# Index-score dot products split into two 64-row TensorE tiles per head pair

A Trainium2 kernel in raw Bass, reviewed for correctness before it was run.

## The reference

~~~python
import math
import jax, jax.numpy as jnp
from jax import lax
import numpy as np
D_MODEL = 2048
BATCH = 1
SEQ = 256
DEPTH = 1
N_HEADS = 8
HEAD_DIM = 128
ATTN_DIM = N_HEADS * HEAD_DIM
IDX_HEADS = 16
IDX_DIM = 64
TOPK_MAX = 256
Q_BLOCK = 128
NUM_BUCKETS = 32
MAX_DISTANCE = 128
CONV_CH = 1024
CONV_WIDTH = 31
D_FF = 5632
FFN_RES_WEIGHT = 0.5
EPS = 1e-6
IN_SPLITS = (ATTN_DIM,
             ATTN_DIM,
             ATTN_DIM,
             IDX_HEADS * IDX_DIM,
             IDX_DIM,
             IDX_HEADS,
             2 * CONV_CH,
             2 * D_MODEL)
IN_DIM = int(sum(IN_SPLITS))
IN_OFFSETS = tuple(int(o) for o in np.cumsum(IN_SPLITS)[:-1])
kernel_name = "hybrid_dsa_conformer_gated_macaron"
def rmsnorm(x, g):
    xf = x.astype(jnp.float32)
    y = xf * lax.rsqrt(jnp.mean(xf * xf, axis=-1, keepdims=True) + EPS)
    return (y * g.astype(jnp.float32)).astype(x.dtype)
def layernorm(x, g, b):
    xf = x.astype(jnp.float32)
    mu = jnp.mean(xf, axis=-1, keepdims=True)
    var = jnp.mean(jnp.square(xf - mu), axis=-1, keepdims=True)
    y = (xf - mu) * lax.rsqrt(var + EPS)
    return (y * g.astype(jnp.float32) + b.astype(jnp.float32)).astype(x.dtype)
def swiglu(x, wg, wu, wd):
    return (jax.nn.silu(x @ wg) * (x @ wu)) @ wd
def t5_bucket(dist):
    max_exact = NUM_BUCKETS // 2
    n = jnp.maximum(dist, 0)
    nf = jnp.maximum(n, max_exact).astype(jnp.float32)
    large = max_exact + (jnp.log(nf / max_exact) / math.log(MAX_DISTANCE / max_exact)
                         * (NUM_BUCKETS - max_exact)).astype(jnp.int32)
    large = jnp.minimum(large, NUM_BUCKETS - 1)
    return jnp.where(n < max_exact, n, large)
def dsa_attention(q, k, v, q_idx, k_idx, w_idx, rel_bias):
    B, S = q.shape[0], q.shape[1]
    topk = min(TOPK_MAX, S // 4)
    nb = S // Q_BLOCK
    s_pos = jnp.arange(S, dtype=jnp.int32)
    k_idx_f = k_idx.astype(jnp.float32)
    bias_tab = rel_bias.astype(jnp.float32)
    scale = HEAD_DIM ** -0.5
    def to_blocks(a):
        return jnp.moveaxis(a.reshape((B, nb, Q_BLOCK) + a.shape[2:]), 1, 0)
    def block_fn(args):
        qb, qib, wb, t0 = args
        t_pos = t0 + jnp.arange(Q_BLOCK, dtype=jnp.int32)
        dots = jnp.einsum('bthd,bsd->bths', qib.astype(jnp.float32), k_idx_f) * (IDX_DIM ** -0.5)
        score = jnp.einsum('bths,bth->bts', jax.nn.relu(dots), wb.astype(jnp.float32))
        causal = s_pos[None, :] <= t_pos[:, None]
        score = jnp.where(causal[None], score, -jnp.inf)
        _, sel = lax.top_k(score, topk)
        valid = sel <= t_pos[None, :, None]
        k_sel = jax.vmap(lambda kk, ii: kk[ii])(k, sel)
        v_sel = jax.vmap(lambda vv, ii: vv[ii])(v, sel)
        logits = jnp.einsum('bthd,btkhd->bthk', qb.astype(jnp.float32),
                            k_sel.astype(jnp.float32)) * scale
        bias = bias_tab[t5_bucket(t_pos[None, :, None] - sel)]
        logits = logits + jnp.moveaxis(bias, 3, 2)
        logits = jnp.where(valid[:, :, None, :], logits, -jnp.inf)
        p = jax.nn.softmax(logits, axis=-1)
        out = jnp.einsum('bthk,btkhd->bthd', p, v_sel.astype(jnp.float32))
        return out.astype(v.dtype)
    starts = jnp.arange(nb, dtype=jnp.int32) * Q_BLOCK
    out = lax.map(block_fn, (to_blocks(q), to_blocks(q_idx), to_blocks(w_idx), starts))
    return jnp.moveaxis(out, 0, 1).reshape(B, S, ATTN_DIM)
def conv_module(glu_in, dw, dw_b, ln_g, ln_b, w_pw2):
    a, gate = jnp.split(glu_in, 2, axis=-1)
    h = a * jax.nn.sigmoid(gate)
    h = lax.conv_general_dilated(h, dw[:, None, :].astype(h.dtype), window_strides=(1,),
                                 padding=[(CONV_WIDTH - 1, 0)],
                                 dimension_numbers=('NWC', 'WIO', 'NWC'),
                                 feature_group_count=CONV_CH) + dw_b
    h = jax.nn.silu(layernorm(h, ln_g, ln_b))
    return h @ w_pw2
def setup_inputs(seed: int = 0) -> dict:
    key = jax.random.key(seed)
    ks = iter(jax.random.split(key, 32))
    f32 = jnp.float32
    def w(shape, fan_in):
        return jax.random.normal(next(ks), (DEPTH,) + shape, f32) * fan_in ** -0.5
    def gain(n):
        return 1.0 + 0.05 * jax.random.normal(next(ks), (DEPTH, n), f32)
    def small(n, s=0.02):
        return s * jax.random.normal(next(ks), (DEPTH, n), f32)
    x = jax.random.normal(next(ks), (BATCH, SEQ, D_MODEL), f32)
    rel_bias = 0.5 * jax.random.normal(next(ks), (NUM_BUCKETS, N_HEADS), f32)
    return {
        "x": x,
        "rel_bias": rel_bias,
        "ffn1_pre_g": gain(D_MODEL),
        "ffn1_wg": w((D_MODEL, D_FF), D_MODEL),
        "ffn1_wu": w((D_MODEL, D_FF), D_MODEL),
        "ffn1_wd": w((D_FF, D_MODEL), D_FF),
        "ffn1_post_g": gain(D_MODEL),
        "mix_pre_g": gain(D_MODEL),
        "w_in": w((D_MODEL, IN_DIM), D_MODEL),
        "b_gate": small(2 * D_MODEL, 0.1),
        "w_o": w((ATTN_DIM, D_MODEL), ATTN_DIM),
        "conv_dw": w((CONV_WIDTH, CONV_CH), CONV_WIDTH),
        "conv_dw_b": small(CONV_CH),
        "conv_ln_g": gain(CONV_CH),
        "conv_ln_b": small(CONV_CH),
        "w_pw2": w((CONV_CH, D_MODEL), CONV_CH),
        "w_out": w((D_MODEL, D_MODEL), D_MODEL),
        "mix_post_g": gain(D_MODEL),
        "ffn2_pre_g": gain(D_MODEL),
        "ffn2_wg": w((D_MODEL, D_FF), D_MODEL),
        "ffn2_wu": w((D_MODEL, D_FF), D_MODEL),
        "ffn2_wd": w((D_FF, D_MODEL), D_FF),
        "ffn2_post_g": gain(D_MODEL),
    }
def reference(x, rel_bias, ffn1_pre_g, ffn1_wg, ffn1_wu, ffn1_wd, ffn1_post_g,
              mix_pre_g, w_in, b_gate, w_o, conv_dw, conv_dw_b, conv_ln_g, conv_ln_b,
              w_pw2, w_out, mix_post_g, ffn2_pre_g, ffn2_wg, ffn2_wu, ffn2_wd, ffn2_post_g):
    B, S, _ = x.shape
    h = x
    for l in range(DEPTH):
        f = swiglu(rmsnorm(h, ffn1_pre_g[l]), ffn1_wg[l], ffn1_wu[l], ffn1_wd[l])
        h = h + FFN_RES_WEIGHT * rmsnorm(f, ffn1_post_g[l])
        u = rmsnorm(h, mix_pre_g[l])
        proj = u @ w_in[l]
        q, k, v, qi, ki, wi, glu_in, gates = jnp.split(proj, IN_OFFSETS, axis=-1)
        q = q.reshape(B, S, N_HEADS, HEAD_DIM)
        k = k.reshape(B, S, N_HEADS, HEAD_DIM)
        v = v.reshape(B, S, N_HEADS, HEAD_DIM)
        qi = qi.reshape(B, S, IDX_HEADS, IDX_DIM)
        wi = wi * (IDX_HEADS ** -0.5)
        attn = dsa_attention(q, k, v, qi, ki, wi, rel_bias) @ w_o[l]
        conv = conv_module(glu_in, conv_dw[l], conv_dw_b[l], conv_ln_g[l],
                           conv_ln_b[l], w_pw2[l])
        g_attn, g_conv = jnp.split(jax.nn.sigmoid(gates + b_gate[l]), 2, axis=-1)
        mixed = (g_attn * attn + g_conv * conv) @ w_out[l]
        h = h + rmsnorm(mixed, mix_post_g[l])
        f = swiglu(rmsnorm(h, ffn2_pre_g[l]), ffn2_wg[l], ffn2_wu[l], ffn2_wd[l])
        h = h + FFN_RES_WEIGHT * rmsnorm(f, ffn2_post_g[l])
    return h
_drawn_inputs = setup_inputs
def setup_inputs(seed=0):
    import zlib
    import numpy as np
    out = dict(_drawn_inputs(seed))
    spreads = {}
    factors = {'conv_ln_b': 4.273, 'ffn2_post_g': 3.581}
    for name, (base, spread) in spreads.items():
        noise = np.random.default_rng([zlib.crc32(name.encode()), seed]).standard_normal(out[name].shape)
        drawn = base * np.exp(spread * noise) if base else spread * noise
        out[name] = __import__('jax').numpy.asarray(drawn.astype(out[name].dtype))
    for name, factor in factors.items():
        out[name] = (out[name] * factor).astype(out[name].dtype)
    return out
~~~

## The kernel before

This version passed the check below.

Parts that the change does not touch are left out, as marked.

~~~python
import numpy as np
import concourse.bass as bass
from concourse import mybir
from contextlib import ExitStack
P = 128
D = 2048
SEQ = 256
TT = SEQ // P
KT = D // P
FF = 5632
FT = FF // P
CW = 512
EPS = 1e-6
HEADS, HD = 8, 128
IH, IDIM = 16, 64
CONV = 1024
CT = CONV // P
TAPS = 31
PAD = TAPS - 1
TOPK = 64
BUCKETS = 32
RING = 4
SK = 2
BLK = D // CW
KB = CW // P
NH = 2 * BLK
HW = CW // 2
TILED = 3
WARM = 13
MASKED = -1.0e30
TAKEN = -3.0e30
SPAN = 2 * P + P
RELS = 3 * P - 1
Q_AT, K_AT, V_AT, QI_AT = 0, 1024, 2048, 3072
KI_AT = 4096
GLU_AT = KI_AT + IDIM + IH
GATE_AT = GLU_AT + 2 * CONV
NSMALL = IDIM + IH
UP_CHUNKS = FF // CW
UP_SLABS = 2 * KT // SK
DOWN_SLABS = FT // SK
FFN_LEFT = [2, 2]
FFN_SLABS = UP_CHUNKS * UP_SLABS + BLK * DOWN_SLABS
# ... lines 44 to 59 left out
MIX, MIX_END, MIX_FREED = mix_chunks()
SEVEN = (1, 3, 5, 6)
SUMMED = UP_CHUNKS - 1
DOWN_SEVEN = (9, 11, 13, 15, 17, 19)
EXTRA = (5, 7)
SEVEN_OF = (DOWN_SEVEN, DOWN_SEVEN + EXTRA)
PLAIN = [q for q in range(DOWN_SLABS) if q not in SEVEN_OF[1]]
FRONT = PLAIN[:1] + [q for two in zip(PLAIN[1:], SEVEN_OF[1]) for q in two]
REST = [q for q in PLAIN if q not in FRONT]
HALF_SLABS = 2 * DOWN_SLABS
REST2, REST3 = HALF_SLABS + 2 * len(FRONT), HALF_SLABS + 2 * len(FRONT) + len(REST)
CONVERT = {0: (0,), 1: (1,), 2: (2,), 3: (3, 4), 4: (5,), 5: (6,), 6: (7,), 7: (8,), 8: (9,), 10: (10,)}
SEVENS = len(SEVEN) * SUMMED + len(SEVEN_OF[0]) + len(SEVEN_OF[1])
ASUMS = len(SEVEN) + len(DOWN_SEVEN)
COMBINES = SUMMED + 2
OUT_SEVEN = (1, 3, 5, 6)
OUT_SUMMED = SEVENS
OUT_COMBINED = 5 * COMBINES - 1
SCRATCH = 2048
DEEP = 2 * RING
UP_LOADS = UP_CHUNKS * UP_SLABS // DEEP
# ... lines 81 to 83 left out
Z_SUM, P_SUM, R_SUM = range(3)
def build(nc, x, rel_bias, f1_wg, f1_wu, f1_wd, f1_post, w_in, b_gate, w_o, conv_dw,
# ... lines 86 to 88 left out
    ALU, ACT, AX = mybir.AluOpType, mybir.ActivationFunctionType, mybir.AxisListType
    ctx = ExitStack()
    with ctx:
        at = [nc.sbuf_base + (-nc.sbuf_base) % 64]
        WORD = 2048
# ... lines 94 to 156 left out
        conv_out, o_cout = sb("conv_out", [P, CT, SEQ])
        qi_t, o_qi = sb("qi_t", [P, IH // 2, SEQ])
        ki_t, _ = sb("ki_t", [P, 2, SEQ])
        q_t, o_q = sb("q_t", [P, HEADS, SEQ])
        k_t, _ = sb("k_t", [P, HEADS, SEQ])
# ... lines 162 to 191 left out
        banks = ctx.enter_context(nc.psum_tensor("banks", [P, 8, CW], f32))
        acc = banks[:].rearrange("p (b t) n -> p b t n", t=TT)
        msc = banks[:, 4:8, :]
        blocks = msc.rearrange("p b (c t) -> p (b c) t", t=SEQ)
        def spare_blocks(group):
            return banks[:, 4 * group + M6:4 * group + M7 + 1, :].rearrange("p b (c t) -> p (b c) t", t=SEQ)
        kiwi = msc[0:NSMALL, 1, 0:SEQ]
        def block_tiles(block, a, b):
            return blocks[:, block, a * P:b * P].rearrange("p (t n) -> p t n", n=P)
# ... lines 201 to 204 left out
        def sem(name):
            return ctx.enter_context(nc.semaphore(name))
# ... lines 207 to 240 left out
        chan_summed = sem("chan_summed")
        dots_ready, relu_ready, score_added, score_masked, sel_ready, mask_ready = (
            sem("dots_ready"), sem("relu_ready"), sem("score_added"), sem("score_masked"),
            sem("sel_ready"), sem("mask_ready"))
        logit_psum, max_ready, exp_ready, prob_ready, pt_psum, pt_ready, pv_psum, athi_ready, atlo_ready = (
# ... lines 246 to 249 left out
        ROOT_OF_PHASE = [1, 2 + TT, 3 + 2 * TT]
# ... lines 251 to 256 left out
        PRE = [0, KT, 2 * KT]
        DWB, LNG, LNB = 3 * KT, 3 * KT + CT, 3 * KT + 2 * CT
        NVEC = 3 * KT + 3 * CT
# ... lines 260 to 262 left out
        LAST = [(FFN_SLABS, 1, BLK - 1), (MIX_END, MIX["out3"][2], BLK - 1), (MIX_END + FFN_SLABS, 1, BLK - 1)]
        LAST_ADDS = [(0, 2), (2, 4), (4, 6), (6, 7), (7, 8)]
        LEFT = [FFN_LEFT, MIX_FREED, [n + m for n, m in zip(MIX_FREED, FFN_LEFT)]]
# ... lines 266 to 298 left out
        def _(sp):
# ... lines 300 to 304 left out
            XT_BEFORE = {0: (0, 1), 1: (1, 2), 2: (2, 3), 3: (3, 5), 4: (5, 7), 5: (7, 8)}
            X_BEFORE = [9, 10, 11, 12]
# ... lines 307 to 312 left out
            def ffn(f):
                base = ffn_base[f]
                def up(it):
                    for j in range(UP_SLABS):
# ... lines 317 to 326 left out
                        if f and j == RING:
                            sp.wait_ge(mm_done, base)
                        load(j, w[:, k:k + SK, bass.ts(it, CW)], done, deep=True)
                def summed(c, group):
                    for j in range(UP_SLABS):
                        load(j, rows(w_up[f][j % 2])[:, j // 2 * SK:j // 2 * SK + SK, bass.ts(c, CW)],
                             base + UP_SLABS * c + j - DEEP + 1, deep=True)
                up(0)
                summed_chunks(sp.Fori, summed)
# ... lines 336 to 374 left out
        def _(pool):
# ... lines 376 to 389 left out
            def pair_sums(f):
                def one(c, group):
                    for q in SEVEN:
                        slab, full = raw_slot(2 * q + 1, True)
                        pool.wait_ge(full, 16 * loads_in_up(f, c, 2 * q + 1))
                        pool.dma_start(slab[:, 0:CW], rows(w_up[f][1])[:, 2 * q + 1, bass.ts(c, CW)],
# ... lines 396 to 454 left out
        def _(act):
# ... lines 456 to 543 left out
            def ffn(f):
                base, p = ffn_base[f], 2 * f
                def up0():
                    def hi_at(j):
                        hi(j, base + j - RING + 1, loads_in_up(f, 0, j), first=f == 0 and j < RING, deep=True)
                    start_phase(p, hi_at)
                    for j in range(8, 12):
# ... lines 551 to 581 left out
                def summed(c, group):
                    first = isinstance(c, int) and c == 1
                    def hi_at(j):
                        hi(j, base + UP_SLABS * c + j - RING + 1, loads_in_up(f, c, j), deep=True)
                    for q in range(UP_SLABS // 2):
                        seven = seven_before(f, c, SEVEN.index(q)) if q in SEVEN else None
# ... lines 588 to 709 left out
            def small_out(i):
                act.wait_ge(tr_psum, i + 1)
                for t in range(TT):
                    src = half(i)[:, 0, t * P:t * P + NSMALL]
                    for a in range(2):
                        nc.scalar.activation(ki_pad[:, t, a, IDIM * a:IDIM * (a + 1)], src[:, 0:IDIM], ACT.Copy,
                                             scale=stat[:, RSTD + t:RSTD + t + 1])
                    ins = nc.scalar.activation(small[:, t, :], src, ACT.Copy, scale=stat[:, RSTD + t:RSTD + t + 1])
# ... lines 718 to 727 left out
            span("a1", 0, 2)
            evict_tr(0, dwt[:], msc[:, 0, 0:CT * TAPS].rearrange("p (c w) -> p c w", w=TAPS))
            evict_tr(1, rel_rows[:], msc[0:HEADS, 2, 0:RELS])
            span("a1", 2, 4)
            produced("kiwi")
# ... lines 733 to 740 left out
            span("qk0", 0, 1)
            evict_tr(4, ki_t[:], half(4)[:, 0:2, :])
            span("qk0", 1, 4)
            sigmoid_glu(1)
# ... lines 745 to 748 left out
            to_nat("qk0", 6)
            dsts = [qi_t, qi_t, q_t, q_t, k_t, k_t]
            names = [f"qk{i}" for i in range(6)] + ["v0", "v1"]
            for i in range(6):
# ... lines 753 to 769 left out
            def relu(u):
                n = SEQ if u % 2 == 0 else P
                act.wait_ge(dots_ready, u + 1)
                if u >= 2:
                    act.wait_ge(score_added, 2 * (u - 1))
                nc.scalar.activation(relu_d[:, u % 2, 0:2 * n], msc[:, 2 + u % 2, 0:2 * n], ACT.Relu,
                                     scale=float(IDIM) ** -0.5).then_inc(relu_ready, 1)
            to_v(0)
            span("v1", 4, 8)
# ... lines 779 to 816 left out
            def attend(k):
                if 0 <= k - 2 < HEADS:
                    act.wait_ge(pt_psum, k - 1)
                    if k - 2 >= 2:
                        act.wait_ge(pv_psum, k - 3)
                    nc.scalar.activation(p_t[:, k % 2, :], msc[:, 2, 0:SPAN], ACT.Copy).then_inc(pt_ready, 1)
                if 0 <= k - 3 < HEADS:
                    act.wait_ge(pv_psum, k - 2)
                    nc.scalar.activation(attn_hi[:, k - 3, :], msc[:, 3, SEQ * ((k - 3) % 2):SEQ * ((k - 3) % 2) + SEQ],
                                         ACT.Copy).then_inc(athi_ready, 1)
            def exponentials(k):
# ... lines 828 to 888 left out
        def _(dve):
# ... lines 890 to 1016 left out
            def ffn(f):
# ... lines 1018 to 1064 left out
                def up_weight_sums(c, q, seven, opens):
# ... lines 1066 to 1068 left out
                    for n in 2 * q, 2 * q + 1:
                        slab, full = raw_slot(n, True)
                        dve.wait_ge(full, 16 * loads_in_up(f, c, n))
                        halves += slab[:, 0:CW], slab[:, CW:2 * CW]
# ... lines 1073 to 1075 left out
                    dve.wait_ge(wsum_ready, 4 * seven + 2)
                    sums_of_lower_rows(2 * q, True).then_inc(wsum_ready, 2)
                def weight_sums_lo(seven, low=wsum_lo):
                    dve.wait_ge(wsumhi_ready, seven + 1)
# ... lines 1080 to 1093 left out
                def summed(c, group):
                    first = isinstance(c, int) and c == 1
                    n0 = base + UP_SLABS * c
                    for q in range(UP_SLABS // 2):
# ... lines 1098 to 1104 left out
                        for j in 2 * q, 2 * q + 1:
                            lo(j, n0 + j + 1, deep=True)
                        if q == 6 and not first:
                            hidden(c - 1)
                        if q in SEVEN:
                            weight_sums_lo(seven)
                    combine(c, group)
                start_phase(p, lambda j: lo(j, base + j + 1, deep=True))
                for j in range(8, 16):
                    lo(j, base + j + 1, deep=True)
                    if j == (9 if p else 13):
                        row_factor(p)
# ... lines 1117 to 1252 left out
            def add_scores(u):
                t, n, at0 = (1, SEQ, 0) if u % 2 == 0 else (0, P, SEQ)
                dve.wait_ge(relu_ready, u + 1)
                for a, dst in ((0, score), (1, work)):
                    d, h = dst[:, at0:at0 + n], u // 2 * 2 + a
                    src, w = relu_d[:, u % 2, a * n:(a + 1) * n], small[:, t, IDIM + h:IDIM + h + 1]
                    if u < 2:
                        ins = nc.vector.tensor_scalar(d, src, w, None, ALU.mult)
# ... lines 1261 to 1275 left out
            def attend(k):
# ... lines 1277 to 1283 left out
                if 0 <= k - 3 < HEADS:
                    h = k - 3
                    dve.wait_ge(athi_ready, h + 1)
                    nc.vector.tensor_tensor(attn_lo[:, h, :], msc[:, 3, SEQ * (h % 2):SEQ * (h % 2) + SEQ], attn_hi[:, h, :],
                                            ALU.subtract).then_inc(atlo_ready, 1)
                if k < HEADS:
                    lg, s = logit[k % 2], k % 2 * 2
                    dve.wait_ge(logit_psum, k + 1)
                    if k >= 2:
                        dve.wait_ge(pt_psum, k - 1)
                    link(nc.vector.scalar_tensor_tensor(out=lg[:], in0=msc[:, k % 2, 0:SPAN], scalar=float(HD) ** -0.5,
                                                        in1=bias[:, k, ::-1], op0=ALU.mult, op1=ALU.add))
                    for i, a, n in ((0, 0, SEQ), (1, SEQ, P)):
# ... lines 1297 to 1327 left out
            dve.wait_ge(tr_evicted, 4)
            link(nc.vector.tensor_scalar(small[:, :, IDIM:NSMALL], small[:, :, IDIM:NSMALL], float(IH) ** -0.5, None, ALU.mult))
            for name in [f"qk{i}" for i in range(1, 6)] + ["v0", "v1"]:
                for j in range(8):
# ... lines 1332 to 1340 left out
            for j in range(8):
                lo_in("gc1", j)
                if j == 1:
                    dve.wait_ge(ln_psum, 1)
                    mu = msc[:, 0:1, 0:SEQ].to_broadcast([P, CT, SEQ])
                    nc.vector.tensor_tensor(conv_out[:], conv_out[:], mu, ALU.subtract).then_inc(ln_centred, 1)
                add_scores(2 + j)
# ... lines 1348 to 1352 left out
            for j in range(8):
                lo_in("gc2", j)
                if j == 0:
                    dve.wait_ge(ln_psum, 2)
                    nc.vector.tensor_scalar(ln_rstd[:, 0, :], msc[:, 1, 0:SEQ], EPS, None, ALU.add).then_inc(ln_var, 1)
                if j == 3:
                    dve.wait_ge(ln_std, 1)
# ... lines 1360 to 1488 left out
        def _(pe):
            def mm(o, a, b, **kw):
                return nc.tensor.matmul(o, a, b, **kw)
            def slab_tile(t, j, ready, buf, hi_, lo_, first, last, kts=SK, width=CW):
# ... lines 1493 to 1495 left out
                for k in range(kts):
                    mm(o, k_tile(hi_, first + k, t), vh[:, k, :], start=first + k == 0, stop=False)
                    mm(o, k_tile(lo_, first + k, t), vh[:, k, :], start=False, stop=False)
                pe.wait_ge(lo_ready, ready)
                for k in range(kts):
                    ins = mm(o, k_tile(hi_, first + k, t), vl[:, k, :], start=False, stop=first + k == last)
                return ins
            def slab(j, ready, buf, hi_, lo_, first, last, kts=SK, width=CW, opening=False):
                vh, vl = slot_view(whi, j % RING, kts, width), slot_view(wlo, j % RING, kts, width)
                for k in range(kts):
# ... lines 1506 to 1511 left out
                    for t in range(TT):
                        mm(o[t], k_tile(hi_, kt, t), vh[:, k, :], start=kt == 0, stop=False)
                    for t in range(TT):
                        mm(o[t], k_tile(lo_, kt, t), vh[:, k, :], start=False, stop=False)
                    if k == 0:
                        pe.wait_ge(lo_ready, ready)
                    for t in range(TT):
                        ins = mm(o[t], k_tile(hi_, kt, t), vl[:, k, :], start=False, stop=kt == last)
                ins.then_inc(mm_done, 1)
            def last_slabs(p, args_of):
# ... lines 1522 to 1558 left out
                        if j < 2:
                            act_half(p, 3 + j)
                for j in range(TILED, NH):
                    pe.wait_ge(actlo_ready, half_count(p, j))
                    slab(*args_of(j))
                    if p and j < 6:
                        act_half(p, j + 2)
            def seven_products(seven, ready, g, group, opens, closes, acts, sums, low):
                u, b = g + 1, 1 - group
                a11, a12, a22 = acts
                a3, a5, a6, a7 = ([t[:, n, :] for t in sums] for n in (S3, S5, S6, S7))
                b11, b21, b12q, b22 = ([t[:, s, k * CW:(k + 1) * CW] for t in (whi, wlo)]
                                       for s, k in ((g, 0), (g, 1), (u, 0), (u, 1)))
                bp, br, bz = ([t[:, n, :] for t in (wsum_hi, low)] for n in (P_SUM, R_SUM, Z_SUM))
                m1, m5, m6, m7 = (banks[:, 4 * b + n, :] for n in (M1, M5, M6, M7))
                m2, m4, m3 = (banks[:, 4 * group + n, :] for n in (C11, C21, C12))
                def high(o, x, w, opens=False):
                    mm(o, x[0], w[0], start=opens, stop=False)
                    mm(o, x[1], w[0], start=False, stop=False)
                def low_pass(o, x, w, closes=False):
                    return mm(o, x[0], w[1], start=False, stop=closes)
                pe.wait_ge(hi_ready, ready)
                high(m1, a11, b11, opens)
                high(m2, a12, b21)
                pe.wait_ge(lo_ready, ready)
                low_pass(m1, a11, b11, closes)
                low_pass(m2, a12, b21).then_inc(mm_done, 1)
                pe.wait_ge(hi_ready, ready + 1)
                high(m3, a3, b22)
                high(m7, a7, b12q, opens)
                pe.wait_ge(lo_ready, ready + 1)
                low_pass(m3, a3, b22)
                low_pass(m7, a7, b12q, closes).then_inc(mm_done, 1)
                pe.wait_ge(wsumhi_ready, seven + 1)
                high(m5, a5, bp, opens)
                high(m6, a6, br, opens)
                high(m4, a22, bz)
                pe.wait_ge(wsumlo_ready, seven + 1)
                low_pass(m5, a5, bp, closes)
                low_pass(m6, a6, br, closes)
                low_pass(m4, a22, bz).then_inc(wsum_used, 1)
            def ffn(f):
                base, p = ffn_base[f], 2 * f
                def up0():
                    def args_of(j):
                        return j, base + j + 1, j // 8, act_hi, act_lo, (j % 8) * SK, KT - 1
                    for m in range(2):
                        if f:
                            pe.wait_ge(acc_free[m], freed0[f][m])
                        if m == 0:
                            start_phase(p, args_of)
                            continue
                        for j in range(8, 16):
                            slab(*args_of(j))
                def summed(c, group):
                    first = isinstance(c, int) and c == 1
                    n0 = base + UP_SLABS * c
                    for q in range(UP_SLABS // 2):
                        if q in SEVEN:
                            i = SEVEN.index(q)
                            if i == 0 and first:
                                for m in range(2):
                                    pe.wait_ge(acc_free[m], freed0[f][m] + 1)
                                pe.wait_ge(asumlo_ready, ASUMS * f + len(SEVEN))
                            elif i == 0:
                                pe.wait_ge(combined, combined_count(f, c - 1, 5))
                            acts = [[t[:, q, m, k, :] for t in (act_hi, act_lo)] for m, k in ((0, 0), (0, 1), (1, 1))]
                            seven_products(seven_before(f, c, i), n0 + 2 * q + 1, 2 * q % RING, group, i == 0,
                                           i == len(SEVEN) - 1, acts, [asum_hi[:, i], asum_lo[:, i]], wsum_lo)
                        else:
                            for j in 2 * q, 2 * q + 1:
                                if j == 1 and not first:
                                    pe.wait_ge(hf_ready, UP_CHUNKS * f + c - 1)
                                slab(j, n0 + j + 1, 2 * group + j % 2, act_hi, act_lo, SK * q, KT - 1)
                        if q == UP_SLABS // 2 - 1:
                            pe.wait_ge(combined, combined_count(f, c, 2))
                            hidden_transpose(c - 1, 1 - group, first)
                def hidden_transpose(c, group, first=False):
                    if first:
                        pe.wait_ge(acc_free[1], freed0[f][1] + 1)
                    else:
                        pe.wait_ge(hidden_ready, SUMMED * f + c)
                    transposed(nat[:], 0, KB, dst=spare_blocks(group)).then_inc(h_psum, 1)
                up0()
                summed_chunks(pe.Fori, summed)
                down0 = base + UP_CHUNKS * UP_SLABS
                def down_slab(n, q, buf):
                    slab(n, down0 + n + 1, buf, h_hi, h_lo, q * SK, FT - 1)
                def quad(half, n, q):
                    if q in SEVEN_OF[half]:
                        i = SEVEN_OF[half].index(q)
                        acts = [[k_tile(t, 2 * q + k, m) for t in (h_hi, h_lo)] for m, k in ((0, 0), (0, 1), (1, 1))]
                        if q in EXTRA:
                            sums = [t[:, EXTRA.index(q)] for t in (extra_hi, extra_lo)]
                            pe.wait_ge(extra_lo_ready, len(EXTRA) * f + EXTRA.index(q) + 1)
                        else:
                            sums = [t[:, i] for t in (down_hi, down_lo)]
                            pe.wait_ge(asumlo_ready, ASUMS * f + len(SEVEN) + i + 1)
                        seven_products(down_seven(f, half, i), down0 + n + 1, n % RING, 1 - half, i == 0,
                                       i == len(SEVEN_OF[half]) - 1, acts, sums, down_wsum_lo)
                    else:
                        for o in range(2):
                            if half == 0 and q == 0 and o:
                                pe.wait_ge(hf_ready, UP_CHUNKS * f + SUMMED)
                            down_slab(n + o, q, 2 * (1 - half) + o)
                for q in range(DOWN_SLABS):
                    if q % 2 == 0:
                        pe.wait_ge(hlo_ready, UP_CHUNKS * f + q // 2 + 1)
                    if q == DOWN_SEVEN[0]:
                        pe.wait_ge(hf_ready, UP_CHUNKS * (f + 1))
                    quad(0, 2 * q, q)
                    if q == 3:
                        hidden_transpose(SUMMED, 0)
                pe.wait_ge(combined, combined_count(f, SUMMED + 1, 2))
                for i, q in enumerate(FRONT):
                    if i == 2:
                        pe.wait_ge(combined, combined_count(f, SUMMED + 1, 5))
                    quad(1, HALF_SLABS + 2 * i, q)
                for k, q in enumerate(REST):
                    down_slab(REST2 + k, q, 0)
                for k, q in enumerate(REST[:-RING]):
                    down_slab(REST3 + k, q, 1)
                def args_of(j):
                    n = REST3 + len(REST) - RING + j
                    return n, down0 + n + 1, 1, h_hi, h_lo, REST[j - RING] * SK, FT - 1
                last_slabs(p + 1, args_of)
            def slabs(name, a, b, hi_=act_hi, lo_=act_lo, kts=SK, width=CW):
                n0, count, buf, freed = MIX[name]
                if a == 0:
                    pe.wait_ge(acc_free[buf], freed)
                def args_of(j):
                    return j, n0 + j + 1, buf, hi_, lo_, j * kts, count * kts - 1, kts, width
                ahead = RING if name == f"out{BLK - 1}" else 0
                for j in range(a, b - ahead):
                    slab(*args_of(j))
                if ahead:
                    pe.wait_ge(combined, OUT_COMBINED + 5)
                    last_slabs(2, lambda j: args_of(count - RING + j))
            def tr(i, emit):
                if i >= 2:
                    pe.wait_ge(tr_evicted, i - 1)
                emit(KB * (i % 2)).then_inc(tr_psum, 1)
            def tr_nat(i):
                tr(i, lambda b0: transposed(nat[:], b0, KB))
            def tr_dw(b0):
                for c in range(CT):
                    ins = nc.tensor.transpose(msc[:, 0, c * TAPS:(c + 1) * TAPS], dw_rows[:, c * P:(c + 1) * P], ident[0:TAPS, 0:TAPS])
                return ins
            def tr_rel(b0):
                return mm(msc[0:HEADS, 2, 0:RELS], relb[:], onehot[:, 0:RELS], start=True, stop=True)
            def tr_small(b0):
                for t in range(TT):
                    ins = nc.tensor.transpose(blocks[:, b0, t * P:t * P + NSMALL], small_t[:, t * P:(t + 1) * P],
                                              ident[0:NSMALL, 0:NSMALL])
                return ins
            def tr_ki(b0):
                pe.wait_ge(tr_evicted, 4)
                for a in range(2):
                    for t in range(TT):
                        ins = nc.tensor.transpose(blocks[:, b0 + a, t * P:(t + 1) * P], ki_pad[:, t, a, :], ident[:])
                return ins
            def dots(u):
                t, n = (1, SEQ) if u % 2 == 0 else (0, P)
                if u >= 2:
                    pe.wait_ge(relu_ready, u - 1)
                mm(msc[:, 2 + u % 2, 0:2 * n], qi_t[:, u // 2, t * P:(t + 1) * P], ki_t[:, :, 0:n],
                   start=True, stop=True).then_inc(dots_ready, 1)
            def channel_mean(bank):
                pe.wait_ge(chan_summed, bank + 1)
                mm(msc[:, bank, 0:SEQ], mean_w[:], chan[:, bank, :], start=True, stop=True).then_inc(ln_psum, 1)
            def attend(k):
                if k < HEADS:
                    if k >= 2:
                        pe.wait_ge(max_ready, k - 1)
                    o = msc[:, k % 2, :]
                    mm(o[:, 0:SEQ], q_t[:, k, P:SEQ], k_t[:, k, :], start=True, stop=True)
                    mm(o[:, SEQ:SPAN], q_t[:, k, 0:P], k_t[:, k, 0:P], start=True, stop=True).then_inc(logit_psum, 1)
                if 0 <= k - 2 < HEADS:
                    h, lg = k - 2, logit[k % 2]
                    pe.wait_ge(prob_ready, h + 1)
                    if h:
                        pe.wait_ge(pt_ready, h)
                    nc.tensor.transpose(msc[:, 2, 0:P], lg[:, SEQ:SPAN], ident[:])
                    nc.tensor.transpose(msc[:, 2, P:SEQ], lg[:, 0:P], ident[:])
                    nc.tensor.transpose(msc[:, 2, SEQ:SPAN], lg[:, P:SEQ], ident[:]).then_inc(pt_psum, 1)
                if 0 <= k - 3 < HEADS:
                    h = k - 3
                    pe.wait_ge(pt_ready, h + 1)
                    if h:
                        pe.wait_ge(atlo_ready, h)
                    o = msc[:, 3, SEQ * (h % 2):SEQ * (h % 2) + SEQ]
                    mm(o, v_n[:, 0, h * HD:(h + 1) * HD], p_t[:, h % 2, 0:SEQ], start=True, stop=False)
                    mm(o[:, P:SEQ], v_n[:, 1, h * HD:(h + 1) * HD], p_t[:, h % 2, SEQ:SPAN], start=False,
                       stop=True).then_inc(pv_psum, 1)
            pe.wait_ge(consts_ready, 1)
            for _ in range(WARM):
                mm(msc[:, 3, 0:P], ident[:], ident[:], start=True, stop=True)
            ffn(0)
            pe.wait_ge(acc_free[0], MIX["a0"][3])
            start_phase(1, lambda j: (j, MIX["a0"][0] + j + 1, 0, act_hi, act_lo, j * SK, KT - 1))
            slabs("gt0", 0, 5)
            pe.wait_ge(mixrows_full, 48)
            tr(0, tr_dw)
            tr(1, tr_rel)
            slabs("gt0", 5, 8)
            n0 = MIX["kiwi"][0]
            for j in range(4):
                pe.wait_ge(lo_ready, n0 + j + 1)
                vh, vl = slot_view(whi, j, 4, NSMALL), slot_view(wlo, j, 4, NSMALL)
                for k in range(4):
                    kt, o = 4 * j + k, kiwi.rearrange("m (t n) -> m t n", n=P)
                    th, tl = act_hi[:, kt // 2, :, kt % 2, :], act_lo[:, kt // 2, :, kt % 2, :]
                    mm(o, vh[:, k, :], th, start=kt == 0, stop=False)
                    mm(o, vh[:, k, :], tl, start=False, stop=False)
                    ins = mm(o, vl[:, k, :], th, start=False, stop=kt == KT - 1)
                ins.then_inc(mm_done, 1)
            slabs("a1", 0, 3)
            pe.wait_ge(glu_ready, 1)
            pe.wait_ge(kiwi_evicted, 1)
            tr_nat(2)
            slabs("a1", 3, 5)
            tr(3, tr_small)
            slabs("a1", 5, 8)
            slabs("gt1", 0, 5)
            tr(4, tr_ki)
            slabs("gt1", 5, 8)
            slabs("qk0", 0, 7)
            pe.wait_ge(glu_ready, 2)
            tr_nat(5)
            slabs("qk0", 7, 8)
            names = [f"qk{i}" for i in range(6)] + ["v0", "v1"]
            for i in range(6):
                slabs(names[i + 1], 0, 5)
                pe.wait_ge(acc_free[MIX[names[i]][2]], MIX[names[i]][3] + 1)
                tr_nat(6 + i)
                slabs(names[i + 1], 5, 8)
            slabs("v1", 0, 8)
            for j in range(8):
                slabs("gc0", j, j + 1)
                if j == 5:
                    channel_mean(0)
                if j >= 2:
                    dots(j - 2)
            for j in range(8):
                slabs("gc1", j, j + 1)
                dots(6 + j)
                if j == 4:
                    channel_mean(1)
            slabs("gc2", 0, 1)
            dots(14)
            slabs("gc2", 1, 2)
            dots(15)
            slabs("gc2", 2, 8)
            slabs("gc3", 0, 8)
            attend(0)
            pe.wait_ge(convlo_ready, 1)
            for g in range(24):
                if g < 16:
                    slabs(f"pw{g // 4}", g % 4, g % 4 + 1, conv_hi, conv_lo)
                else:
                    slabs("ga0", g - 16, g - 15)
                if g % 2 == 1 and g < 20:
                    attend((g + 1) // 2)
            pe.wait_ge(atlo_ready, HEADS)
            for i in range(BLK):
                slabs(f"wo{i}", 0, 4, attn_hi, attn_lo)
                for j in range(8):
                    if i < BLK - 1:
                        slabs(f"ga{i + 1}", j, j + 1)
                    else:
                        if j == 6:
                            pe.wait_ge(mixlo_ready, BLK)
                        slabs("out0", j, j + 1, mix_hi, mix_lo)
                    if j == 3:
                        pe.wait_ge(mixed_ready, i + 1)
                        if i >= 2:
                            pe.wait_ge(mixlo_ready, i - 1)
                        transposed(nat[:], KB * (i % 2), KB).then_inc(mixed_psum, 1)
            n0 = MIX["out1"][0]
            for q in range(KT // SK):
                if q in OUT_SEVEN:
                    i = OUT_SEVEN.index(q)
                    if i == 0:
                        pe.wait_ge(acc_free[0], MIX["out0"][3] + 1)
                        pe.wait_ge(acc_free[1], MIX["out3"][3])
                    pe.wait_ge(outlo_ready, i + 1)
                    acts = [[k_tile(t, 2 * q + k, m) for t in (mix_hi, mix_lo)] for m, k in ((0, 0), (0, 1), (1, 1))]
                    seven_products(OUT_SUMMED + i, n0 + 2 * q + 1, 2 * q % RING, 1, i == 0, i == len(OUT_SEVEN) - 1,
                                   acts, [out_hi[:, i], out_lo[:, i]], out_wsum_lo)
                else:
                    for j in 2 * q, 2 * q + 1:
                        slab(j, n0 + j + 1, 2 + j % 2, mix_hi, mix_lo, SK * q, KT - 1)
            pe.wait_ge(combined, OUT_COMBINED + 4)
            slabs("out3", 0, 8, mix_hi, mix_lo)
            ffn(1)
_INS = ["x", "rel_bias", "ffn1_wg", "ffn1_wu", "ffn1_wd", "ffn1_post_g", "w_in",
        "b_gate", "w_o", "conv_dw", "w_pw2", "w_out", "mix_post_g",
        "ffn2_wg", "ffn2_wu", "ffn2_wd", "ffn2_post_g"]
_COLUMNS = ["ffn1_pre_g", "mix_pre_g", "ffn2_pre_g", "conv_dw_b", "conv_ln_g", "conv_ln_b"]
def x_tiles(x):
    return np.ascontiguousarray(x.reshape(TT, P, NH, 2, P).transpose(4, 2, 0, 3, 1))
def columns(inputs):
    return np.ascontiguousarray(np.concatenate([np.asarray(inputs[n]).reshape(-1, P).T for n in _COLUMNS], axis=1))
def bucket_rows():
    n = np.maximum(2 * P - 1 - np.arange(RELS)[::-1], 0)
    exact = BUCKETS // 2
    big = exact + (np.log(np.maximum(n, exact).astype(np.float32) / np.float32(exact)) / np.float32(np.log(P / exact))
                   * np.float32(BUCKETS - exact)).astype(np.int32)
    b = np.where(n < exact, n, np.minimum(big, BUCKETS - 1))
    return (np.arange(BUCKETS)[:, None] == b[None, :]).astype(np.float32)
def kernel(**inputs):
    import concourse.bacc as _bacc
    from concourse.bass_utils import run_bass_kernel_spmd as _run
    nc = _bacc.Bacc("TRN2", target_bir_lowering=False, num_devices=1, dynamic_dma_scratch_size=SCRATCH)
    arrays, args = {}, []
    for name in _INS:
        a = np.ascontiguousarray(inputs[name])
        arrays[f"in_{name}_dram"] = a
        ap = nc.dram_tensor(f"in_{name}_dram", a.shape, mybir.dt.from_np(a.dtype), kind="ExternalInput").ap()
        args.append(ap if name == "rel_bias" else ap[0])
    arrays["in_bucket_rows_dram"] = bucket_rows()
    args.append(nc.dram_tensor("in_bucket_rows_dram", (BUCKETS, RELS), mybir.dt.float32, kind="ExternalInput").ap())
    for name, a in ("x_tiles", x_tiles(np.asarray(inputs["x"]))), ("columns", columns(inputs)):
        arrays[f"in_{name}_dram"] = a
        args.append(nc.dram_tensor(f"in_{name}_dram", a.shape, mybir.dt.float32, kind="ExternalInput").ap())
    args.append(nc.dram_tensor("bias_scratch", (HEADS, RELS), mybir.dt.float32).ap())
    o = nc.dram_tensor("out_0_dram", (1, SEQ, D), mybir.dt.float32, kind="ExternalOutput").ap()
    build(nc, *args, o[0])
    r = _run(nc, [arrays], core_ids=[0])
    return r.results[0]["out_0_dram"]
~~~

## The change

The indexer's dots for a pair of heads used one 128-row matmul against a zero-padded `ki_t`, so half of the array multiplied zeros. The new `dots(u)` issues two 64-row matmuls, one per head, placed at row tiles 0 and 64, which `tile_position` names. Each streams only its own `n` key columns, and since their row groups are disjoint the two can share the array. Output layout, PSUM bank and semaphore protocol stay as they were, so `relu` and `add_scores` need no change.

~~~diff
--- before.py
+++ after.py
@@ -1720,10 +1720,13 @@
             def dots(u):
                 t, n = (1, SEQ) if u % 2 == 0 else (0, P)
                 if u >= 2:
                     pe.wait_ge(relu_ready, u - 1)
-                mm(msc[:, 2 + u % 2, 0:2 * n], qi_t[:, u // 2, t * P:(t + 1) * P], ki_t[:, :, 0:n],
-                   start=True, stop=True).then_inc(dots_ready, 1)
+                for a in range(2):
+                    r = slice(IDIM * a, IDIM * (a + 1))
+                    ins = mm(msc[:, 2 + u % 2, a * n:(a + 1) * n], qi_t[r, u // 2, t * P:(t + 1) * P], ki_t[r, a, 0:n],
+                             start=True, stop=True, tile_position=(IDIM * a, 0))
+                ins.then_inc(dots_ready, 1)
             def channel_mean(bank):
                 pe.wait_ge(chan_summed, bank + 1)
                 mm(msc[:, bank, 0:SEQ], mean_w[:], chan[:, bank, :], start=True, stop=True).then_inc(ln_psum, 1)
             def attend(k):
~~~

## The check

The check is the build for the chip, then a run in the instruction-level simulator with its race detector on. The run must end, and the outputs must be finite and agree with the reference within bounds. The ways it can end:

A. it passes
B. a data race: two accesses to the same memory (SBUF, PSUM or DRAM) that nothing orders, a PSUM bank conflict among them
C. a semaphore race: a wait that different increments can meet, or an increment or clear that is not ordered with a wait and can change what the wait sees
D. deadlock or hang: instructions wait on each other for ever, whether the build finds the cycle, the simulator stops, or the run times out
E. NaN or inf turns up in an output or on the way
F. wrong values: finite, but they differ from the reference by more than the check allows
G. a read of memory that was never written or still holds another tile's data, or an access out of bounds
H. the build refuses the kernel: no space, an operand or instruction that the hardware rules do not allow, or a check of the builder such as low-precision accumulation
I. the chip stops the program with an error

## The review, before the run

**Values and layout.** `ki_pad[:, t, a, IDIM * a:IDIM * (a + 1)]` places the index key in rows 64a to 64a+63 of `ki_t[:, a, :]`. The old product therefore gave head `u // 2 * 2 + a` in columns `a*n` to `(a+1)*n`. The new slices `qi_t[r, ...]` and `ki_t[r, a, 0:n]` keep those rows and drop only products with the zero padding. The output slice matches what `add_scores` reads, `relu_d[:, u % 2, a * n:(a + 1) * n]`. At most the rounding order changes.

**Shapes.** Both operands start at partition 0 or 64 and the output starts at partition 0, so `tile_position=(IDIM * a, 0)` agrees with the operands. For even `u`, n is 256 and the pair fills 512 fp32 columns, exactly one bank. For odd `u`, n is 128 and the pair fills 256 columns. Neither matmul crosses a bank. What remains for the builder is whether it takes `tile_position` without an explicit tile size for these operands.

**Semaphores.** `ins.then_inc(dots_ready, 1)` sits on the second matmul only, so each call still adds 1. The calls are u = 0..5 in gc0, 6..13 in gc1, then 14 and 15, giving 16 increments. `act.wait_ge(dots_ready, u + 1)` still matches. PE matmuls complete in program order, so one increment on the last covers both. No cycle is added.

**Bank reuse across trips.** `dots(u)` waits for `relu_ready >= u - 1`, which means relu(u-2), the last reader of bank `2 + u % 2`, has finished. The bytes written are the same as before and the bytes read are a subset, so ordering against ACT, DVE and earlier evictions is unchanged.

**Written bits.** The second matmul's `start=True` clears the bits of the whole bank but leaves the first one's data. Neither half is accumulated onto afterwards. `attend` already writes two start/stop groups into one bank (`o[:, 0:SEQ]` and `o[:, SEQ:SPAN]`), so this pattern is established. No unwritten memory is read.

**Neighbouring matmuls.** The slabs before and after use all 128 rows, so they share row groups with both tiles and do not overlap them. Slab accumulators for gc0 to gc2 lie in banks 0 to 3, while the dots lie in banks 6 and 7.

**Least trusted place: the two matmuls of one call against each other.** The first uses array rows 0–63 and the second rows 64–127. Their row groups are disjoint and no wait stands between them, so they may run concurrently, which is the aim of the change. Both write `msc[:, 2 + u % 2, ...]`, the same bank, on all 128 partitions and therefore all four quadrants.

The Trainium skill's PSUM page says that different row tiles may not access one PSUM bank at the same time and that software must prevent it. It reports a collision from 4 fp32 columns per matmul upward. Here each writes 128 or 256 columns. Disjoint columns do not help, because the conflict is per bank and quadrant. The Trainium skill's TensorE page gives the row-packing recipe with one PSUM bank per row tile, and this code does not follow it.

The old single matmul had no such partner. The two matmuls in `attend` share a bank safely because both use the full 128 rows and so cannot overlap. The first exposed pair is `dots(0)`, writing columns 0:256 and 256:512 of bank 6.

A safe form would give each head its own bank, or keep the two tiles from overlapping.

The remaining doubt is whether the race detector models concurrency between row tiles of one engine. If it treats PE as strictly serial, the values are right and the run passes.

Chances: A 0.36, B 0.50, C 0.01, D 0.01, E 0.01, F 0.03, G 0.01, H 0.06, I 0.01.

Forecast: B

## The result

The version failed with a data race.

~~~text
PsumBankConflict: PSUM bank conflict (core 0): PE WRITE(banks) and the earlier PE WRITE(banks) both use PSUM bank 6, partitions 0-31, and nothing orders them: the earlier instruction is PE instruction #4455 and engine PE is only synchronized with PE instructions through #4406. PSUM collision: two Tensor Engine matmuls from different row tiles (stationary operands at SBUF partitions 0 and 64, tiling mode 64x128) write the same PSUM bank quadrant (partitions 0-127 and 0-127) without ordering. The PE array runs different row tiles of one tiling mode concurrently; on trn2 this is NRT error 1004 (PSUM_COLLISION) at 4 or more fp32 columns per matmul and silently wrong sums at 1-2 columns. Order the two with a semaphore wait, or put them on different banks. (neuron-cc's scheduler fences such pairs, in a pass concourse does not run; Tile serializes the accesses to each PSUM bank.)
Prior Instruction I-12687 :  PE Matmult out=[dt.float32@banks_set+3072:[[4096, 128], [1, 256]]] in=[dt.float32@ki_t_94_set:[[512, 64], [1, 256]], dt.float32@qi_t_93_set+128:[[2048, 64], [1, 128]]] start_tensor_calc=True stop_tensor_calc=True tile_size=(64, 128) tile_position=(0, 0) 
Current Instruction I-12688 :  PE Matmult out=[dt.float32@banks_set+3328:[[4096, 128], [1, 256]]] in=[dt.float32@ki_t_94_set+33024:[[512, 64], [1, 256]], dt.float32@qi_t_93_set+131200:[[2048, 64], [1, 128]]] start_tensor_calc=True stop_tensor_calc=True tile_size=(64, 128) tile_position=(64, 0)  update:S[dots_ready]++1
~~~

## The repair

A later version passed the same check. Against the failing version:

~~~diff
--- before.py
+++ after.py
@@ -766,19 +766,19 @@
                 for t in range(TT):
                     ins = nc.scalar.activation(v_n[:, t, i * CW:(i + 1) * CW], acc[:, buf, t, :], ACT.Copy,
                                                scale=stat[:, RSTD + t:RSTD + t + 1])
                 ins.then_inc(acc_free[buf], 1)
             def relu(u):
                 n = SEQ if u % 2 == 0 else P
                 act.wait_ge(dots_ready, u + 1)
                 if u >= 2:
                     act.wait_ge(score_added, 2 * (u - 1))
-                nc.scalar.activation(relu_d[:, u % 2, 0:2 * n], msc[:, 2 + u % 2, 0:2 * n], ACT.Relu,
+                nc.scalar.activation(relu_d[:, u % 2, 0:2 * n].rearrange("p (a n) -> p a n", n=n), msc[:, 2:4, 0:n], ACT.Relu,
                                      scale=float(IDIM) ** -0.5).then_inc(relu_ready, 1)
             to_v(0)
             span("v1", 4, 8)
             span("gc0", 0, 4)
             to_v(1)
             for j in range(4, 8):
                 hi_in("gc0", j)
                 if j >= 6:
                     relu(j - 6)
@@ -1713,23 +1713,23 @@
                 return ins
             def tr_ki(b0):
                 pe.wait_ge(tr_evicted, 4)
                 for a in range(2):
                     for t in range(TT):
                         ins = nc.tensor.transpose(blocks[:, b0 + a, t * P:(t + 1) * P], ki_pad[:, t, a, :], ident[:])
                 return ins
             def dots(u):
                 t, n = (1, SEQ) if u % 2 == 0 else (0, P)
-                if u >= 2:
-                    pe.wait_ge(relu_ready, u - 1)
+                if u >= 1:
+                    pe.wait_ge(relu_ready, u)
                 for a in range(2):
                     r = slice(IDIM * a, IDIM * (a + 1))
-                    ins = mm(msc[:, 2 + u % 2, a * n:(a + 1) * n], qi_t[r, u // 2, t * P:(t + 1) * P], ki_t[r, a, 0:n],
+                    ins = mm(msc[:, 2 + a, 0:n], qi_t[r, u // 2, t * P:(t + 1) * P], ki_t[r, a, 0:n],
                              start=True, stop=True, tile_position=(IDIM * a, 0))
                 ins.then_inc(dots_ready, 1)
             def channel_mean(bank):
                 pe.wait_ge(chan_summed, bank + 1)
                 mm(msc[:, bank, 0:SEQ], mean_w[:], chan[:, bank, :], start=True, stop=True).then_inc(ln_psum, 1)
             def attend(k):
                 if k < HEADS:
                     if k >= 2:
                         pe.wait_ge(max_ready, k - 1)
~~~

## Which parts matter

Each of these was run through the same check:

- only the part of the repair at lines 775 to 775 (from `nc.scalar.activation(relu_d[:, u % 2, 0:2 * n], msc[:, 2 + u % 2, 0:2 `) of the failing version: failed with a data race, as before
- only the part of the repair at lines 1722 to 1726 (from `if u >= 2:`) of the failing version: gave wrong values ("output 0 (1, 256, 2048): relative error 2.037e-01 (under 2e-2 is asked for); farthest at (0, 229, 1227): -0.550061821937561 for -3.8104958534240723")

## Why

**The fault.** The new `dots(u)` issues two matmuls in a loop over `a`. With `r = slice(IDIM * a, IDIM * (a + 1))` and `tile_position=(IDIM * a, 0)`, the first uses stationary rows 0–63 and the second rows 64–127. Both write `msc[:, 2 + u % 2, a * n:(a + 1) * n]`, which is one bank on all 128 partitions. No wait stands between them.

**From the code to the message.** The printed operands identify the call.

- Output offset 3072 is 6 × 512, so bank 6 from column 0. Offset 3328 is 256 columns further in the same bank. With 256 columns per matmul, `n` is `SEQ` and `u` is even.
- The `qi_t` offset of 128 means `u // 2` is 0 and `t` is 1, so this is `dots(0)`. It is the first call, made in the gc0 loop at `j` = 2. The second matmul's 131200 is 64 × 2048 + 128, the same tile from partition 64.
- For `u` = 0 the function executes no wait at all. The tool reports PE as synchronized only through its instruction #4406, while the first matmul is #4455.

The tool treats different row tiles of one tiling mode (64x128) as concurrent, so PE program order does not separate them. Disjoint columns do not help, because the conflict is per bank and quadrant. The same pair stands in all 16 calls; the check stopped at the first. The old form was one 128-row matmul with no partner.

**What cures it.** The output becomes `msc[:, 2 + a, 0:n]`: head `a` goes to bank 6 + `a`. The two tiles may still overlap, but no longer share a bank. This is one of the two remedies the tool names, and it removes the collision rather than hiding it.

**What that line forces.** The other repair lines follow from the new layout.

- `relu` must gather the pair from two banks: `msc[:, 2:4, 0:n]`, written through `relu_d[:, u % 2, 0:2 * n].rearrange("p (a n) -> p a n", n=n)`. The layout of `relu_d` that `add_scores` reads is unchanged.
- Each call now uses both banks, so `dots(u)` must wait until relu(u-1) has read them. The old wait, `relu_ready` at `u - 1`, covered the calls only up to relu(u-2). The new one is `pe.wait_ge(relu_ready, u)` from `u >= 1`. The alternation between two banks is given up.

**What the partial runs decide.** With only the `relu` change, the same data race remains, since PE still puts both tiles in one bank. With only the `dots` change, the race no longer stops the run, but values are wrong by 2.037e-01.

In that second run the old `relu` reads bank 6 for even `u`, where only head 0 was written; columns 256:512 hold older data. For odd `u` it reads bank 7, where head 1's result sits in head 0's place. Both parts are therefore needed.

**Not settled.** The wait change was not run apart from the bank change. By the code, leaving the old wait would let `dots(u)` overwrite banks that relu(u-1) may still be reading; not run. A semaphore wait between the two matmuls in the old single-bank layout, which the tool also offers, was not run either. No run shows timing, so whether the split gains anything is unknown.

## On a chip

Very probably it would do harm. The Trainium skill's page "PSUM — Partial Sum Buffer" reports, as measured on trn2, that two TensorE writes from different row tiles of one tiling mode into one bank and quadrant raise error 1004 from 4 fp32 columns per matmul upward. Each matmul here writes 256 or 128 columns; this kernel itself was not run on a chip.

## The review in hindsight

The review was right in letter, cause and place. The deciding step was to set the two matmuls of one call against each other: "Their row groups are disjoint and no wait stands between them", followed by the observation that both write `msc[:, 2 + u % 2, ...]` on all four quadrants. It also counted out `dots(0)` and bank 6 as the first exposed pair, which the tool's offsets confirm. One of its two suggested forms, a bank per head, is the repair that passed.

Its remaining doubt was whether the race detector models row-tile concurrency inside one engine. The run settles that it does.

One real flaw: the sentence "Slab accumulators for gc0 to gc2 lie in banks 0 to 3" quotes no line, and the `MIX` entries that would show it come from `mix_chunks()`, which is left out. The result does not depend on it.

## What to carry to other kernels

When one matmul is split into row tiles with `tile_position`, treat pieces that write one PSUM bank and quadrant as concurrent writers: give each row tile its own PSUM bank, or put a semaphore wait that covers the first matmul, or an explicit drain, between the two. Disjoint columns and program order on PE are not enough. When the outputs move to other banks, follow the move to the reader's access pattern and recount the reuse wait: here the bank change without the reader's change gave wrong values.
